# A change to a kernel

A Trainium2 kernel in raw Bass. Each change is traced through the code before it is run; then its result is given, and at the end why.

## The inputs

From the reference program:

~~~python
D_MODEL = 1024
BATCH = 1
SEQ = 512
DEPTH = 2
DEC_BATCH = 8
DEC_SEQ = 16
PAST_LEN = 1024
CHUNK = 64
N_MIXERS = 2
N_ATTN = (DEPTH + 1) // 2
N_GMLP = DEPTH // 2
N_HEADS = 8
HEAD_DIM = D_MODEL // N_HEADS
N_KV_HEADS = 2
ROPE_FRAC_DIV = 4
ROPE_THETA = 500000.0
N_IDX_HEADS = 8
IDX_DIM = 64
TOPK_MAX = 256
Q_BLOCK = 128
O_Q = N_HEADS * HEAD_DIM
O_K = O_Q + N_KV_HEADS * HEAD_DIM
O_V = O_K + N_KV_HEADS * HEAD_DIM
O_QI = O_V + N_IDX_HEADS * IDX_DIM
O_KI = O_QI + IDX_DIM
ATTN_PROJ = O_KI + N_IDX_HEADS
D_GM = D_MODEL
GM_GROUPS = 8
GM_CHUNK = 128
D_FF = 2816
CONV_W = 3
PLE_DIM = 256
EPS = 1e-6
NEG_INF = -1e30
kernel_name = 'hybrid_dsa_gmlp_streaming_step'
_drawn_inputs = setup_inputs
def setup_inputs(seed: int = 0) -> dict:
    key = jax.random.key(seed)
    ks = jax.random.split(key, 32)
    f32 = jnp.float32
    def nrm(k, shape, scale):
        return jax.random.normal(k, shape, f32) * scale
    def gain(k, shape):
        return 1.0 + 0.05 * jax.random.normal(k, shape, f32)
    return {
        'x_prompt': nrm(ks[0], (BATCH, SEQ, D_MODEL), 1.0),
        'x_sample': nrm(ks[1], (DEC_BATCH, DEC_SEQ, D_MODEL), 1.0),
        'cache_k': nrm(ks[2], (N_ATTN, DEC_BATCH, PAST_LEN, N_KV_HEADS, HEAD_DIM), 1.0),
        'cache_v': nrm(ks[3], (N_ATTN, DEC_BATCH, PAST_LEN, N_KV_HEADS, HEAD_DIM), 1.0),
        'cache_kidx': nrm(ks[4], (N_ATTN, DEC_BATCH, PAST_LEN, IDX_DIM), 1.0),
        'state_ffn_conv': nrm(ks[5], (DEPTH, DEC_BATCH, CONV_W - 1, 2 * D_FF), 1.0),
        'p_prompt': nrm(ks[6], (DEPTH, BATCH, SEQ, PLE_DIM), 1.0),
        'p_sample': nrm(ks[7], (DEPTH, DEC_BATCH, DEC_SEQ, PLE_DIM), 1.0),
        'norm_mix': gain(ks[8], (DEPTH, D_MODEL)),
        'attn_w_in': nrm(ks[9], (N_ATTN, D_MODEL, ATTN_PROJ), D_MODEL ** -0.5),
        'attn_q_norm': gain(ks[10], (N_ATTN, HEAD_DIM)),
        'attn_k_norm': gain(ks[11], (N_ATTN, HEAD_DIM)),
        'attn_w_out': nrm(ks[12], (N_ATTN, N_HEADS * HEAD_DIM, D_MODEL), (N_HEADS * HEAD_DIM) ** -0.5),
        'gmlp_w_in': nrm(ks[13], (N_GMLP, D_MODEL, 2 * D_GM), D_MODEL ** -0.5),
        'gmlp_v_norm': gain(ks[14], (N_GMLP, D_GM)),
        'gmlp_w_spatial': nrm(ks[15], (N_GMLP, GM_GROUPS, GM_CHUNK, GM_CHUNK), GM_CHUNK ** -0.5),
        'gmlp_b_spatial': gain(ks[16], (N_GMLP, GM_GROUPS, GM_CHUNK)),
        'gmlp_w_out': nrm(ks[17], (N_GMLP, D_GM, D_MODEL), D_GM ** -0.5),
        'norm_ffn': gain(ks[18], (DEPTH, D_MODEL)),
        'ffn_w_up': nrm(ks[19], (DEPTH, D_MODEL, 2 * D_FF), D_MODEL ** -0.5),
        'ffn_conv_w': nrm(ks[20], (DEPTH, CONV_W, 2 * D_FF), CONV_W ** -0.5),
        'ffn_conv_b': nrm(ks[21], (DEPTH, 2 * D_FF), 0.01),
        'ffn_w_down': nrm(ks[22], (DEPTH, D_FF, D_MODEL), D_FF ** -0.5),
        'norm_ple': gain(ks[23], (DEPTH, D_MODEL)),
        'ple_w_gate': nrm(ks[24], (DEPTH, D_MODEL, D_MODEL), D_MODEL ** -0.5),
        'ple_w_proj': nrm(ks[25], (DEPTH, PLE_DIM, D_MODEL), PLE_DIM ** -0.5),
    }
def setup_inputs(seed=0):
    import zlib
    import numpy as np
    out = dict(_drawn_inputs(seed))
    spreads = {}
    factors = {'attn_q_norm': 6.177, 'ffn_conv_b': 6.374, 'norm_ple': 5.291, 'gmlp_b_spatial': 2.678}
    for name, (base, spread) in spreads.items():
        noise = np.random.default_rng([zlib.crc32(name.encode()), seed]).standard_normal(out[name].shape)
        drawn = base * np.exp(spread * noise) if base else spread * noise
        out[name] = __import__('jax').numpy.asarray(drawn.astype(out[name].dtype))
    for name, factor in factors.items():
        out[name] = (out[name] * factor).astype(out[name].dtype)
    return out
~~~

## The kernel

This version passes the check below. Parts that the changes do not touch are left out, as marked.

~~~python
from contextlib import ExitStack
import concourse.bass as bass
from concourse import mybir
F32, F32R, BF16 = mybir.dt.float32, mybir.dt.float32r, mybir.dt.bfloat16
ACT = mybir.ActivationFunctionType
ALU = mybir.AluOpType
AX = mybir.AxisListType.X
P = 128
D = 1024
KC = D // P
TP, NB, TQ = 512, 8, 16
TS = NB * TQ
T = TP + TS
TT = T // P
PAST = 1024
KEYS = PAST + TQ
H, G, R = 8, 2, 4
HI = 8
DI = 64
# ... lines 20 to 23 left out
WU = 256
CONV_ROOM = 7424
EPS = 1e-6
SCALE = float(P) ** -0.5
NEG = -1e30
# ... lines 29 to 36 stand in the diff
def counts(keys):
    return {k: n + 1 for n, k in enumerate(keys)}
def phases():
    out = [("qkv", [KC] * 9), ("attn_out", [KC] * 4)]
# ... lines 41 to 47 left out
PH = phases()
UNITS = [(name, i, k) for name, ks in PH for i, k in enumerate(ks)]
# ... lines 50 to 58 stand in the diff
for _k, _w in zip(UNITS, WIDTH):
    OFFSET.append(OFFSET[-1] + P * _k[2] * _w)
OPERANDS = ["mix0", "attn", "ffn0", "ple0", "mix1", "gate", "ffn1", "ple1"]
NORMS = ["mix0", "ffn0", "ple0", "mix1", "ffn1", "ple1"]
def bass_hybrid_step(nc, weights, xT_in, pT_in, gains_in, qkgain_in, rope_in, ident_in, onehot_in, qeq_in,
                     keyT_in, val_in, kidxT_in, pastT_in, convw_in, vgain_in, spat_in, spat_s_in, sbias_in,
                     yT_out, k_out, v_out, ki_out, gv_out, conv_out):
    with ExitStack() as ctx:
        def sb(name, shape, dt=F32, stack=ctx):
            return stack.enter_context(nc.sbuf_tensor(name, shape, dt))
        def sem(name):
            return ctx.enter_context(nc.semaphore(name))
        with ExitStack() as ix:
            kidx_b = [sb(f"kidx_b{i}", [P, KEYS], F32, ix) for i in range(2)]
            score_s = sb("score_s", [P, KEYS], F32, ix)
            w_sel = sb("w_sel", [P, 4, 2, 2 * TQ], F32, ix)
            bias_s = sb("bias_s", [P, KEYS], BF16, ix)
            w_rows = sb("w_rows", [P, P], F32, ix)
            relu_last = sb("relu_last", [P, KEYS], F32, ix)
            qeq = sb("qeq", [P, TQ], F32, ix)
            found = sb("found", [P, 8], F32, ix)
            guess = sb("guess", [P, 2], mybir.dt.int32, ix)
        xT = sb("xT", [P, KC, T])
        w_raw = [sb(f"w_raw{i}", [P, KC * WU]) for i in range(2)]
# ... lines 83 to 88 stand in the diff
        inv_rms = sb("inv_rms", [P, T])
        ident = sb("ident", [P, P])
# ... lines 91 to 97 left out
        rcol = sb("rcol", [P, 8, TT])
        warm = sb("warm", [P, 1])
        at = ExitStack()
        qT = sb("qT", [P, H, T], F32, at)
        kT = sb("kT", [P, G, T], F32, at)
        vtok = sb("vtok", [P, TT, G * P], F32, at)
        qiT = sb("qiT", [P, HI // 2, TP], F32, at)
# ... lines 105 to 117 left out
        rope = sb("rope", [P, TT, 48], F32, pj)
        qkgain = sb("qkgain", [P, 2, P], F32, pj)
        hstat = sb("hstat", [P, 3, TT * 2], F32, pj)
        rope_q = sb("rope_q", [P, 4, TT, 16], F32, pj)
        q_scale = sb("q_scale", [P, 1], F32, pj)
        score_p = [None] + [sb(f"score_p{j}", [P, (j + 1) * P], F32, pj) for j in range(1, 4)]
        relu_p = [sb(f"relu_p{i}", [P, TP], F32, pj) for i in range(2)]
        best = sb("best", [P, 4, 8], F32, pj)
        pj.close()
        ad = ExitStack()
        key_b = [sb(f"key_b{i}", [P, G, KEYS], F32, ad) for i in range(KV)]
        val_b = [sb(f"val_b{i}", [P, 9, G * P], F32, ad) for i in range(KV)]
        bias_p = [sb(f"bias_p{j}", [P, (j + 1) * P], BF16, ad) for j in range(4)]
        onehot = sb("onehot", [P, NB * P], BF16, ad)
        probs = [sb(f"probs{i}", [P, KEYS], F32, ad) for i in range(2)]
# ... lines 133 to 140 stand in the diff
            sb("before_proj", [P, 8, T], F32, over)
            proj = sb("proj", [P, KC, T], F32, over)
# ... lines 143 to 149 left out
        w_hi_1 = sb("w_hi_1", [P, KC * WU], F32R)
        w_lo_1 = sb("w_lo_1", [P, KC * WU], F32R)
# ... lines 152 to 172 left out
        def w_hi(u):
            return slots_hi[u >= BASE["attn_out"]][u % 2]
        def w_lo(u):
            return slots_lo[u >= BASE["attn_out"]][u % 2]
        psum = ctx.enter_context(nc.psum_tensor("psum", [P, 8, 512], F32))
        flat = psum[:, :, :].rearrange("p b c -> p (b c)")
        NU = len(UNITS)
        FIRST = {name: BASE[name] for name, _ in PH}
        LAST = {name: BASE[name] + len(ks) - 1 for name, ks in PH}
        by_pool = [KI]
# ... lines 183 to 190 left out
        w_hi_ready, n_w_hi_ready = sem("w_hi_ready"), counts(range(NU))
        s_w0, w0_hi, w0_lo = sem("s_w0"), sem("w0_hi"), sem("w0_lo")
        w_lo_ready, n_w_lo_ready = sem("w_lo_ready"), counts([u for u in range(NU) if u not in by_pool])
        w_lo_pool, n_w_lo_pool = sem("w_lo_pool"), counts(by_pool)
# ... lines 195 to 202 left out
        squared, n_squared = sem("squared"), counts(norm_keys)
# ... lines 204 to 215 left out
        row_sum, n_row_sum = sem("row_sum"), counts(row_norms)
        row_rms, n_row_rms = sem("row_rms"), counts(row_norms)
# ... lines 218 to 225 stand in the diff
        s_kout = sem("s_kout")
        s_vout = sem("s_vout")
        s_kiout = sem("s_kiout")
        idx_s = [(m, c, r) for m in range(NB // 2) for c in range(3) for r in range(2)]
# ... lines 230 to 236 stand in the diff
        s_kidx = [sem("s_kidx0"), sem("s_kidx1")]
        kidx_new, n_kidx_new = sem("kidx_new"), counts(range(NB // 2))
        s_qeq, s_onehot = sem("s_qeq"), sem("s_onehot")
        rope_q_ready, q_scale_ready = sem("rope_q_ready"), sem("q_scale_ready")
        s_xr = sem("s_xr")
        pool_zero, n_pool_zero = sem("pool_zero"), counts(["w_sel"])
        w_rows_ready, n_w_rows_ready = sem("w_rows_ready"), counts([0])
        w_rows_turned, n_w_rows_turned = sem("w_rows_turned"), counts([0])
        w_sel_ready, n_w_sel_ready = sem("w_sel_ready"), counts([0])
# ... lines 246 to 252 left out
        S0, S1 = H, H + NB
# ... lines 254 to 270 left out
        v_sq, n_v_sq = sem("v_sq"), counts(range(TT))
        v_rms, n_v_rms = sem("v_rms"), counts([0])
        v_norm, n_v_norm = sem("v_norm"), counts(range(TT))
# ... lines 274 to 304 left out
        def f32(ap):
            return ap.bitcast(F32)
# ... lines 307 to 310 left out
        def after_projection(eng):
            eng.wait_ge(free_act, n_free_act[LAST["qkv"], 1])
            eng.wait_ge(turned_out, len(n_turned_out))
            eng.wait_ge(s_kout, 32)
        def lower_part(eng, u):
            if u in by_pool:
                eng.wait_ge(w_lo_pool, n_w_lo_pool[u])
# ... lines 318 to 320 left out
        def _(sp):
            def load_unit(u):
# ... lines 323 to 325 left out
                sp.dma_start(w_raw[u % 2][:, 0:n // P],
                             weights[OFFSET[u]:OFFSET[u + 1]].rearrange("(p c) -> p c", p=P)).then_inc(w_loaded[u % 2], 16)
# ... lines 328 to 330 left out
            sp.dma_start(w_raw[0][:, 0:half], first[:, 0:half]).then_inc(s_w0, 16)
            sp.dma_start(xT[:, 1:2, :], xT_in[:, 1:2, :]).then_inc(s_x[1], 16)
            sp.dma_start(w_raw[0][:, half:], first[:, half:]).then_inc(w_loaded[0], 16)
# ... lines 334 to 359 left out
            for b in range(NB):
                if b >= KV:
                    sp.wait_ge(logits, n_logits[S0 + b - KV])
# ... lines 363 to 365 left out
                if b < KV:
                    sp.dma_start(val_b[b][:, 0:8, :], val_in[b]).then_inc(s_val[b], 16)
                    sp.dma_start(val_b[b][0:TQ, 8, :], vtok[TQ * b:TQ * b + TQ, TT - 1, :]).then_inc(s_val[b], 16)
# ... lines 369 to 396 left out
                done = first_ple + 5
            for n in range(KC):
# ... lines 399 to 405 stand in the diff
                if c == 0:
                    pe.wait_ge(s_kidx[m % 2], 32 * (m // 2 + 1))
                    pe.wait_ge(kidx_new, n_kidx_new[m])
                if m or c:
                    pe.wait_ge(relu_s_act, n_relu_s_act[divmod(3 * m + c - 1, 3)])
                    pe.wait_ge(relu_s_dve, n_relu_s_dve[divmod(3 * m + c - 1, 3)])
                for r in range(2):
                    rows = slice(DI * r, DI * r + DI)
                    pe.matmul(psum[:, r, 0:w], qi_two[rows, m, :], kidx_b[m % 2][rows, k0:k0 + w],
                              start=True, stop=True).then_inc(idx_s_ready, 1)
            def sel(m, c, k0, w):
                if m == c == 0:
                    pe.wait_ge(w_sel_ready, n_w_sel_ready[0])
                pe.wait_ge(relu_s_act, n_relu_s_act[m, c])
                pe.wait_ge(relu_s_dve, n_relu_s_dve[m, c])
                for r in range(2):
                    k = m // 2 + 2 * r
                    last = pe.matmul(psum[32 * k:32 * k + 32, 4 + c, 0:w], w_sel[:, k, m % 2, :],
                                     relu_s[m % 2][r][:, k0:k0 + w], start=(m % 2 == 0), stop=(m % 2 == 1))
                if c == 2:
                    last.then_inc(sel_done, 1)
            def head_pair(n):
                if n:
                    pe.wait_ge(relu_p_ready, n_relu_p_ready[2 * n - 1])
                for half in range(2):
                    j, h = idx_p[2 * n + half]
# ... lines 432 to 443 stand in the diff
            after_projection(pe)
            def scores(s):
                kind, a, h = att[s]
                if kind == "p":
                    if S1 <= s < S1 + 3:
                        pe.wait_ge(exp_done, n_exp_done[S1 - 1])
                    elif s >= 3:
# ... lines 451 to 454 left out
                    pe.matmul(psum[:, s % 3, 0:w], ident_b[:, :], bias_p[a][:, :], start=True, stop=False)
                    pe.matmul(psum[:, s % 3, 0:w], qT[:, h, P * a:P * a + P], kT[:, h // R, 0:w],
# ... lines 457 to 507 left out
            def turn_rows(s):
                pe.wait_ge(o_scaled, n_o_scaled[s])
                pe.transpose(psum[:, 6 + s % 2, P:2 * P], o_row[s % 2][:, :], ident[:, :]).then_inc(o_turned, 1)
# ... lines 511 to 521 left out
        def _(pe):
# ... lines 523 to 554 left out
            def product_a(u, hi, lo, ready=None):
# ... lines 556 to 560 left out
                for j, tiles in enumerate((range(4), (4,))):
                    free(u, j)
                    if u == INDEX_AFTER + 1 and j:
                        pe.wait_ge(relu_p_ready, len(n_relu_p_ready))
# ... lines 565 to 625 left out
            def row_stats(norm):
                pe.wait_ge(summed, n_summed[norm, KC - 1])
                for i in range(2):
                    last = pe.matmul(psum[:, 6 + i, 0:T // 2], ones[:, :], square_sum[:, i * T // 2:(i + 1) * T // 2],
                                     start=True, stop=True)
                last.then_inc(row_sum, 1)
            def col_stats(norm):
                pe.wait_ge(summed, n_summed[norm, KC - 1])
                for t in range(TT):
                    last = pe.matmul(psum[:, 5, t:t + 1], square_sum[:, P * t:P * t + P], ones[:, 0:1],
                                     start=True, stop=True)
                last.then_inc(col_sum, 1)
            def turn(i, e):
                if (i, e) not in n_turned:
                    return
                pe.wait_ge(z_done, n_z_done[i])
                before = [k for k in n_turned if k[1] == e and k[0] < i]
# ... lines 643 to 654 stand in the diff
                last.then_inc(turned, 1)
            def extra(u, j):
                name, i, _ = UNITS[u]
                if name == "qkv" and i == j == 0:
                    pe.wait_ge(s_const, 16 * 5)
                    pe.wait_ge(s_const_pool, 2)
                    pe.transpose(psum[:, 5, P:2 * P], qkgain[:, 0, :], ident[:, :])
                    col_stats("mix0")
                if name == "qkv" and i == KI + 1 and j == 0:
                    turn(KI, 0)
# ... lines 665 to 671 stand in the diff
                    col_stats("mix1")
                    row_stats("mix1")
# ... lines 674 to 681 left out
            def mix(n):
# ... lines 683 to 688 left out
                for t in range(TT):
# ... lines 690 to 695 left out
            for i in range(9):
                if i == KI:
                    product_ki(i, a_hi_0, a_lo_0)
# ... lines 699 to 705 stand in the diff
            for l in range(2):
                if l:
# ... lines 708 to 719 left out
                                  (lambda k: pe.wait_ge(h_lo, n_h_lo[l, off_part[q] + k])) if i == 0 else None)
                product_proj(FIRST[f"ple{l}"], l)
# ... lines 722 to 728 stand in the diff
                    if c == 0 and m >= 2:
# ... lines 730 to 742 stand in the diff
            act.activation(score_s[:, :], flat[:, 2048:2048 + KEYS], ACT.Identity, bias=found[:, 0:1]).then_inc(score_taken, 1)
        def attention_act(act, split_hi):
            after_projection(act)
            def turn_out_probs(s):
# ... lines 747 to 750 left out
                if kind == "p":
                    w = a + 1
                    src = psum[:, 3 + s % 3, 0:P * w].rearrange("p (i r) -> p i r", r=P)
# ... lines 754 to 757 left out
            def take_out(s):
                kind, a, h = att[s]
                act.wait_ge(out_ready, n_out_ready[s])
                if kind == "s" and a + KV < NB:
                    b = a + KV
                    act.dma_start(val_b[b % KV][:, 0:8, :], val_in[b]).then_inc(s_val[b % KV], 16)
                    act.dma_start(val_b[b % KV][0:TQ, 8, :], vtok[TQ * b:TQ * b + TQ, TT - 1, :]).then_inc(s_val[b % KV], 16)
                o = psum[:, 6 + s % 2, 0:P]
                act.wait_ge(sum_inverse, n_sum_inverse[s])
                act.activation(o_row[s % 2][:, :], o, ACT.Copy, scale=stat[:, 3, s:s + 1]).then_inc(o_scaled, 1)
# ... lines 768 to 794 left out
        def gated_mlp_act(act, split_hi, root_col, root_row, operand_hi, square_x):
# ... lines 796 to 817 left out
            act.activation(rcol[:, 6, :], rcol[:, 5, :], ACT.Sqrt, bias=eps[:, 0:1], scale=1.0 / D).then_inc(v_rms, 1)
# ... lines 819 to 838 left out
        def _(act):
# ... lines 840 to 842 left out
            def split_hi(u):
# ... lines 844 to 849 left out
                act.activation(w_hi(u)[:, 0:n], w_raw[u % 2][:, 0:n], ACT.Copy).then_inc(w_hi_ready, 1)
# ... lines 851 to 858 left out
            def root_row(norm):
                act.wait_ge(row_sum, n_row_sum[norm])
                act.activation(rms[:, :].rearrange("p (a t) -> p a t", a=2), psum[:, 6:8, 0:T // 2], ACT.Sqrt,
                               bias=eps[:, 0:1], scale=1.0 / D).then_inc(row_rms, 1)
# ... lines 863 to 866 left out
            for n in range(KC):
                act.wait_ge(x_load[n], 16)
                operand_hi("mix0", n, a_hi_0, xT[:, n, :], 0)
                if n == 0:
                    act.wait_ge(s_w0, 16)
                    act.activation(w_hi(0)[:, 0:WU * KC // 2], w_raw[0][:, 0:WU * KC // 2], ACT.Copy).then_inc(w0_hi, 1)
                if n == 1:
                    act.wait_ge(w_loaded[0], 16)
                    act.activation(w_hi(0)[:, WU * KC // 2:], w_raw[0][:, WU * KC // 2:], ACT.Copy)\
                       .then_inc(w_hi_ready, 1)
# ... lines 877 to 893 left out
            def project(i):
# ... lines 895 to 900 left out
                if 2 <= i < V:
                    act.wait_ge(turned, n_turned[i - 2, 0 if i - 2 == KI else 1])
                if i == KI + 2:
                    act.wait_ge(s_kiout, 32)
                if i == KI:
                    act.wait_ge(product, n_product[i, 0])
                    act.activation(halves(z_ki[0:WKI, :]), psum[0:WKI, 0:2, 0:T // 2], ACT.Copy).then_inc(free_act, 1)
                    act.wait_ge(product, n_product[i, 1])
                    for t in range(TT):
                        last = act.activation(dst[:, t, 0:WKI], psum[:, 2, WKI * t:WKI * t + WKI], ACT.Copy,
                                              scale=rcol[:, 4, t:t + 1])
                    last.then_inc(free_act, 1)
                    turn_out(i - 1, 0)
                    turn_out(i - 1, 1)
                    return
                for j, tiles in enumerate((range(4), (4,))):
                    act.wait_ge(product, n_product[i, j])
                    for t in tiles:
                        last = act.activation(dst[:, t, :],
                                              psum[:, 2 * j + t % 4 // 2, WU * (t % 2):WU * (t % 2) + WU],
                                              ACT.Copy, scale=rcol[:, 4, t:t + 1])
# ... lines 922 to 928 stand in the diff
                        act.wait_ge(free_act, n_free_act[i, j])
                        head_squares(i, tiles)
# ... lines 931 to 937 stand in the diff
                        for h in range(2):
                            zh = z[i % 2][:, t, P * h:P * h + P]
                            last = act.activation(zh, zh, ACT.Copy, scale=hstat[:, 2, 2 * t + h:2 * t + h + 1])
                    last.then_inc(head_normed, 1)
            def turn_out(i, e):
                if (i, e) in n_turned:
                    act.wait_ge(turned, n_turned[i, e])
                    src = flat[:, 2048 + 1024 * e:2048 + 1024 * e + T]
                    if Q <= i < KU:
                        h = 2 * (i - Q) + e
                        if h == 0:
                            act.wait_ge(q_scale_ready, 1)
                        act.activation(qT[:, h, 0:TP], src[:, 0:TP], ACT.Copy, scale=q_scale[:, 0:1])
                        last = act.activation(q_smp[:, :, TQ * h:TQ * h + TQ], seqs(src[:, TP:T]), ACT.Copy,
# ... lines 952 to 959 stand in the diff
                            for r in range(2):
                                last = act.activation(qi_two[DI * r:DI * r + DI, :, c:c + TQ],
                                                      src[a:a + DI, TP + 64 * r:TP + 64 * r + 64]
                                                      .rearrange("p (m q) -> p m q", q=TQ), ACT.Copy)
                    else:
                        last = act.activation(kiT[:, :], src, ACT.Copy)
                    last.then_inc(turned_out, 1)
# ... lines 967 to 973 stand in the diff
            for n in range(KC):
# ... lines 975 to 1052 left out
        def search(dve, link, bits):
            for bit in bits:
                if bit == 30:
                    dve.wait_ge(score_taken, n_score_taken[0])
                dve.tensor_scalar(bias_s[:, :], score_s[:, :], f32(guess[:, 0:1]), 0.0, ALU.is_ge, ALU.add,
                                  accum_out=found[:, 1:2]).then_inc(counted, 1)
                dve.wait_ge(counted, n_counted[bit])
                link(dve.tensor_scalar(guess[:, 1:2], found[:, 1:2], TOPK_S - 0.5, float(1 << bit), ALU.is_lt, ALU.mult))
                if bit:
                    link(dve.scalar_tensor_tensor(out=guess[:, 0:1], in0=guess[:, 1:2], scalar=1 << (bit - 1),
                                                  in1=guess[:, 0:1], op0=ALU.bitwise_xor, op1=ALU.bitwise_xor))
# ... lines 1064 to 1078 stand in the diff
                link(dve.tensor_scalar(bias_p[j][:, :], score_p[j][:, :], TAKEN / 2, NEG, ALU.is_gt, ALU.mult))
                dve.memset(bias_p[j][0:64, P * j + 64:P * j + P], NEG).then_inc(bias_ready, 1)
            def inverse_sum(s):
                dve.wait_ge(exp_done, n_exp_done[s])
                dve.reciprocal(stat[:, 3, s:s + 1], stat[:, 2, s:s + 1]).then_inc(sum_inverse, 1)
            def row_max(s):
                if s:
                    inverse_sum(s - 1)
                kind, a, h = att[s]
                src = psum[:, s % 3, 0:P * (a + 1)] if kind == "p" else flat[:, 0:KEYS]
                dve.wait_ge(logits, n_logits[s])
                dve.tensor_reduce(stat[:, 1, s:s + 1], src, AX, ALU.max, negate=True).then_inc(neg_max, 1)
            link(dve.memset(bias_p[0][:, :], 0.0))
            dve.memset(bias_p[0][0:64, 64:P], NEG).then_inc(bias_ready, 1)
            row_max(0)
# ... lines 1094 to 1101 stand in the diff
                for _ in range(2):
                    find([1, 2])
# ... lines 1104 to 1108 left out
            for s in range(S1, NA):
                row_max(s)
# ... lines 1111 to 1121 left out
        def _(dve):
            links = [0]
            def link(ins):
                links[0] += 1
                ins.then_inc(chain, 1)
                dve.wait_ge(chain, links[0])
            def split_lo(u):
                if u >= NU:
                    return
                n = (OFFSET[u + 1] - OFFSET[u]) // P
                dve.wait_ge(w_hi_ready, n_w_hi_ready[u])
                dve.tensor_tensor(w_lo(u)[:, 0:n], w_raw[u % 2][:, 0:n], f32(w_hi(u)[:, 0:n]), ALU.subtract)\
                   .then_inc(w_lo_ready, 1)
            def operand_lo(stage, n, hi, lo, src, gain=None):
                dve.wait_ge(op_hi, n_op_hi[stage, n])
                dve.scalar_tensor_tensor(out=lo[:, n, :], in0=src, scalar=1.0 if gain is None else gains[:, gain, n:n + 1],
                                         in1=f32(hi[:, n, :]), op0=ALU.mult, op1=ALU.subtract).then_inc(op_lo, 1)
            def inverse_col(norm):
                dve.wait_ge(col_sum, n_col_sum[norm])
                dve.tensor_scalar(rcol[:, 0, :], psum[:, 5, 0:TT], 1.0 / D, EPS, ALU.mult, ALU.add).then_inc(col_ms, 1)
# ... lines 1142 to 1146 left out
                dve.tensor_tensor(rcol[:, 4, :], rcol[:, 2, :], rcol[:, 3, :], ALU.mult).then_inc(col_inv, 1)
# ... lines 1148 to 1158 left out
            for n in range(KC):
# ... lines 1160 to 1163 left out
                if n == 0:
                    dve.wait_ge(w0_hi, 1)
                    dve.tensor_tensor(w_lo(0)[:, 0:WU * KC // 2], w_raw[0][:, 0:WU * KC // 2],
                                      f32(w_hi(0)[:, 0:WU * KC // 2]), ALU.subtract).then_inc(w0_lo, 1)
                if n == 1:
# ... lines 1169 to 1175 stand in the diff
                zv = zz[:, :, 0:heads * width].rearrange("p t (h d) -> p t h d", d=width)
                x1, x2 = zv[:, :, :, 0:half], zv[:, :, :, half:2 * half]
                n = heads * half
                tmp = [zs[:, :, m * 64:m * 64 + n].rearrange("p t (h d) -> p t h d", d=half) for m in range(4)]
                cos = rope[:, :, tab:tab + half].unsqueeze(2).broadcast_to([P, TT, heads, half])
                sin = rope[:, :, tab + half:tab + 2 * half].unsqueeze(2).broadcast_to([P, TT, heads, half])
                cos1 = cos2 = cos
                sin1 = sin2 = sin
                if tables is not None:
                    cos1, sin2, cos2, sin1 = [tables[:, m].unsqueeze(2).broadcast_to([P, TT, heads, half]) for m in range(4)]
                dve.tensor_tensor(tmp[0], x1, cos1, ALU.mult)
                dve.tensor_tensor(tmp[1], x2, sin2, ALU.mult)
                dve.tensor_tensor(tmp[2], x2, cos2, ALU.mult)
                link(dve.tensor_tensor(tmp[3], x1, sin1, ALU.mult))
                dve.tensor_tensor(x1, tmp[0], tmp[1], ALU.subtract)
# ... lines 1191 to 1199 left out
            def sum_heads(n):
                j, h = idx_p[n]
                dve.wait_ge(relu_p_ready, n_relu_p_ready[n])
                w = P * (j + 1)
                src, acc, wcol = relu_p[n % 2][:, 0:w], score_p[j][:, :], wi[:, j, h:h + 1]
                if h == 0:
                    ins = dve.tensor_scalar(acc, src, wcol, None, ALU.mult)
                else:
                    dve.wait_ge(summed_heads, n_summed_heads[n - 1])
                    ins = dve.scalar_tensor_tensor(out=acc, in0=src, scalar=wcol, in1=acc, op0=ALU.mult, op1=ALU.add)
                ins.then_inc(summed_heads, 1)
                if h == HI - 1:
                    dve.wait_ge(summed_heads, n_summed_heads[n])
                    link(dve.memset(score_p[j][0:64, P * j + 64:P * j + P], NEG))
            def project(i):
# ... lines 1215 to 1221 left out
                if i == INDEX_AFTER:
                    dve.wait_ge(w_rows_turned, n_w_rows_turned[0])
                    dve.wait_ge(pool_zero, n_pool_zero["w_sel"])
                    for par in range(2):
                        last = dve.tensor_copy(w_sel[:, :, par, TQ * par:TQ * par + TQ],
                                               psum[:, 7, 0:P].rearrange("p (k e q) -> p k e q", e=2, q=TQ)[:, :, par, :])
                    last.then_inc(w_sel_ready, 1)
                left = 31 - sum(sum(BITS[k]) for k in BITS if k < i)
                early, late = BITS.get(i, (0, 0))
                search(dve, link, range(left - 1, left - 1 - early, -1))
                left -= early
                if i == V:
                    return
                if i:
                    dve.wait_ge(z_done, n_z_done[i - 1])
# ... lines 1237 to 1261 stand in the diff
                    link(rotate(zz, 1, DI, 8, 32))
                    dve.tensor_copy(zz[:, :, DI:2 * DI], zz[:, :, 0:DI]).then_inc(z_done, 1)
                    dve.wait_ge(s_qeq, 16)
                    for par in range(2):
                        last = dve.tensor_tensor(w_rows[:, 64 * par:64 * par + 64].rearrange("p (h q) -> p h q", q=TQ),
                                                 qeq[:, :].unsqueeze(1).broadcast_to([P, 4, TQ]),
                                                 wi[:, TT - 1, :].rearrange("p (h e) -> p e h", e=2)[:, par, :].unsqueeze(2).broadcast_to([P, 4, TQ]),
# ... lines 1269 to 1274 stand in the diff
                        if c == 0 and m >= 2:
# ... lines 1276 to 1283 stand in the diff
            for i in range(9):
                project(i)
                if i == INDEX_AFTER:
                    index_dve()
            after_projection(dve)
            attention_dve(dve, link, split_lo, find, mark)
# ... lines 1290 to 1297 left out
            for i in range(4):
                split_lo(FIRST["attn_out"] + i + 1)
# ... lines 1300 to 1303 left out
            for l in range(2):
                if l:
# ... lines 1306 to 1313 left out
                    for t in range(TT):
                        dve.scalar_tensor_tensor(out=v_tok[:, t, :], in0=v_tok[:, t, :], scalar=rcol[:, 7, t:t + 1],
                                                 in1=vgain[:, :], op0=ALU.mult, op1=ALU.mult).then_inc(v_norm, 1)
                    for i in range(4):
                        u = FIRST["gmlp_u"] + i
                        split_lo(u + 1)
                        for j in range(2):
# ... lines 1321 to 1336 left out
                            dve.tensor_tensor(u_act[:, :], u_act[:, :], mixed[:, :], ALU.mult).then_inc(gated, 1)
# ... lines 1338 to 1344 left out
                for q, np_ in enumerate(PARTS):
                    for i in range(np_):
# ... lines 1347 to 1355 left out
                        for j in range(2):
                            dve.wait_ge(product, n_product[u, j])
                            dve.tensor_tensor(halves(ci[j][:, 2:2 + TP]), bank2(j, 256), halves(inv_rms[:, 0:TP]), ALU.mult)
                            dve.tensor_tensor(padded18(ci[j]), seqs(psum[:, 2 * j + 1, 256:384]), seqs(inv_rms[:, TP:T]),
                                              ALU.mult).then_inc(free_dve, 1)
                        for j in range(2):
# ... lines 1362 to 1365 left out
                            dve.scalar_tensor_tensor(out=co[j][:, :], in0=ci[j][:, 0:CW], scalar=convw[:, l, ch, 0:1],
                                                     in1=co[j][:, :], op0=ALU.mult, op1=ALU.add).then_inc(conv_done, 1)
# ... lines 1368 to 1375 left out
                        dve.tensor_tensor(g_lo[:, i, :], hidden[:, :], f32(g_hi[:, i, :]), ALU.subtract).then_inc(h_lo, 1)
# ... lines 1377 to 1418 left out
        def gated_mlp_pool(pool):
            for n in range(KC):
# ... lines 1421 to 1423 left out
                if n == 0:
                    pool.wait_ge(v_norm, len(n_v_norm))
                    pool.dma_start(gv_out, v_tok[:, TT - 1, :]).then_inc(s_gv, 16)
        @block.gpsimd
        def _(pool):
            pool.memset(ones[:, :], 1.0).then_inc(s_const_pool, 1)
            pool.memset(eps[:, :], EPS).then_inc(s_const_pool, 1)
            def add_squares(norm):
                for n in range(KC):
# ... lines 1433 to 1442 left out
                                pool.wait_ge(col_sum, n_col_sum[NORMS[i - 1]])
                        ins = pool.tensor_copy(square_sum[:, :], square[:, k % 2, :])
# ... lines 1445 to 1450 stand in the diff
                pool.tensor_tensor(rope_q[:, m], rope[:, :, tab:tab + 16],
                                   qkgain[:, 0, 16 * half:16 * half + 16].unsqueeze(1).broadcast_to([P, TT, 16]), ALU.mult)\
                    .then_inc(rope_q_ready, 1)
# ... lines 1454 to 1468 stand in the diff
                for r in range(2):
                    rows, c = slice(DI * r, DI * r + DI), TP + TQ * (m + 4 * r)
                    ins = pool.tensor_copy(kidx_b[m % 2][rows, PAST:KEYS], kiT[rows, c:c + TQ])
                ins.then_inc(kidx_new, 1)
            pool.wait_ge(z_done, n_z_done[KU])
            pool.dma_start(k_out[0:TP].rearrange("(t p) c -> p t c", p=P), z[KU % 2][:, 0:4, :]).then_inc(s_kout, 16)
            pool.dma_start(k_out[TP:T], z[KU % 2][:, 4, :]).then_inc(s_kout, 16)
            pool.wait_ge(free_act, n_free_act[V, 1])
# ... lines 1477 to 1479 left out
            for b in range(NB):
                if b >= KV:
                    pool.wait_ge(logits, n_logits[S0 + b - KV])
                pool.tensor_copy(key_b[b % KV][:, :, PAST:KEYS], kT[:, :, TP + TQ * b:TP + TQ * b + TQ]).then_inc(key_new, 1)
# ... lines 1484 to 1576 left out
    data = {
        "weights": weights,
        "xT": chunked(both(a["x_prompt"], a["x_sample"])),
        "pT": np.stack([chunked(both(a["p_prompt"][l], a["p_sample"][l])) for l in range(2)], axis=1),
        "gains": gains.reshape(6, KC, P).transpose(2, 0, 1),
        "qkgain": np.broadcast_to(np.stack([a["attn_q_norm"][0], a["attn_k_norm"][0]])[None], (P, 2, P)),
# ... lines 1583 to 1617 left out
~~~

## The check

Each version is built for the chip and then run in the instruction-level simulator with its race detector on. The run must end, and the outputs must be finite and agree with the reference within bounds. A version can fail by a data race, a semaphore race, a deadlock, NaN or inf, wrong values, a read of memory that it has not written, or a refusal by the build. The simulator fills memory that was never written with NaN and refuses most reads of bytes that still belong to an earlier tile.

## Change 1, to the kernel above

~~~diff
--- before.py
+++ after.py
@@ -29,8 +29,8 @@
 TAKEN = -3e38
 TOPK_P, TOPK_S = 128, 256
 KV = 3
-BITS = {4: (4, 2), 5: (4, 2), 6: (4, 2), 7: (3, 2), 8: (3, 0)}
-LATE_BITS = 5
+BITS = {3: (3, 2), 4: (4, 2), 5: (4, 2), 6: (4, 2), 7: (4, 0), 8: (2, 0)}
+LATE_BITS = 2
 ZQ, ZK, ZV, ZQI, ZKI, ZW, ZEND = 0, 1024, 1280, 1536, 2048, 2112, 2120
 PADW = 2 + TP + NB * (2 + TQ) + 16
 CW = TP + NB * (2 + TQ)
@@ -50,9 +50,9 @@
 BASE = {}
 for _n, (_name, _i, _k) in enumerate(UNITS):
     BASE.setdefault(_name, _n)
-KI, Q, KU, V = 2, 3, 7, 8
-ZSTART = [ZQI, ZQI + WU, ZKI, ZQ, ZQ + WU, ZQ + 2 * WU, ZQ + 3 * WU, ZK, ZV]
-INDEX_AFTER = 3
+QI, KI, Q, KU, V = (0, 2), 1, 3, 7, 8
+ZSTART = [ZQI, ZKI, ZQI + WU, ZQ, ZQ + WU, ZQ + 2 * WU, ZQ + 3 * WU, ZK, ZV]
+INDEX_AFTER = 2
 WKI = ZEND - ZKI
 WIDTH = [D if k == PC else WKI if (name, i) == ("qkv", KI) else WU for name, i, k in UNITS]
 OFFSET = [0]
@@ -83,6 +83,7 @@
         with ExitStack() as ix:
             relu_all = [sb(f"relu_s{i}", [P, KEYS], F32, ix) for i in range(3)] + [relu_last]
             relu_s = [relu_all[0:2], relu_all[2:4]]
+            found_eq, found_rank = relu_all[0:2]
         square = sb("square", [P, 2, T])
         square_sum = sb("square_sum", [P, T])
         rms = sb("rms", [P, T])
@@ -133,8 +134,6 @@
         probsT = [sb(f"probsT{i}", [P, 9, P], F32, ad) for i in range(2)]
         o_row = [sb(f"o_row{i}", [P, P], F32, ad) for i in range(2)]
         stat = sb("stat", [P, 4, 40], F32, ad)
-        found_rank = sb("found_rank", [P, KEYS], F32, ad)
-        found_eq = sb("found_eq", [P, KEYS], F32, ad)
         ad.close()
         at.close()
         with ExitStack() as over:
@@ -218,8 +217,8 @@
         chain = sem("dve_chain")
         head_sum = sem("head_sum")
         head_rms, n_head_rms = sem("head_rms"), counts(range(Q, V))
-        head_inv, n_head_inv = sem("head_inv"), counts(range(Q + 1, V))
-        head_normed, n_head_normed = sem("head_normed"), counts(range(Q + 1, V))
+        head_inv, n_head_inv = sem("head_inv"), counts(range(Q, V))
+        head_normed, n_head_normed = sem("head_normed"), counts(range(Q, V))
         z_done, n_z_done = sem("z_done"), counts(range(V))
         turned, n_turned = sem("turned"), counts([(i, e) for i in range(V) for e in range(1 if i == KI else 2)])
         turned_out, n_turned_out = sem("turned_out"), counts(list(n_turned))
@@ -230,7 +229,8 @@
         idx_s_ready, n_idx_s_ready = sem("idx_s_ready"), counts(idx_s)
         relu_s_act, n_relu_s_act = sem("relu_s_act"), counts([(m, c) for m, c, r in idx_s if r == 0])
         relu_s_dve, n_relu_s_dve = sem("relu_s_dve"), counts([(m, c) for m, c, r in idx_s if r == 1])
-        idx_p = [(j, h) for j in (3, 2, 1) for h in range(HI)]
+        idx_p = [(j, h) for h0 in (0, 4) for j in (3, 2, 1) for h in range(h0, h0 + 4)]
+        PAIRS_AHEAD = 4
         idx_p_ready, n_idx_p_ready = sem("idx_p_ready"), counts(range(len(idx_p)))
         relu_p_ready, n_relu_p_ready = sem("relu_p_ready"), counts(range(len(idx_p)))
         summed_heads, n_summed_heads = sem("summed_heads"), counts(range(len(idx_p)))
@@ -399,7 +399,7 @@
                 sp.wait_ge(x_ready, n_x_ready["out", n])
                 sp.dma_start(yT_out[:, n, :], xT[:, n, :]).then_inc(s_y, 16)
             sp.wait_ge(s_y, 16 * KC)
-        def index_pe(pe):
+        def index_pe(pe, turn):
             pe.wait_ge(free_act, n_free_act[INDEX_AFTER, 1])
             pe.wait_ge(turned_out, n_turned_out[KI, 0])
             def samples(m, c, k0, w):
@@ -432,12 +432,19 @@
                     rows, w = slice(DI * half, DI * half + DI), P * (j + 1)
                     pe.matmul(psum[:, 2 + half, 0:w], qiT[rows, h // 2, P * j:P * j + P],
                               kiT[rows, 0:w], start=True, stop=True).then_inc(idx_p_ready, 1)
+            for n in range(PAIRS_AHEAD):
+                head_pair(n)
+                if n == 1:
+                    turn(INDEX_AFTER, 0)
+                    turn(INDEX_AFTER, 1)
+            pe.wait_ge(turned_out, n_turned_out[INDEX_AFTER, 1])
             for m in range(NB // 2):
                 for c, (k0, w) in enumerate(chunks(KEYS)):
                     samples(m, c, k0, w)
                     if m:
                         sel(m - 1, c, k0, w)
-                    head_pair(3 * m + c)
+                    if c:
+                        head_pair(PAIRS_AHEAD + 2 * m + c - 1)
             for c, (k0, w) in enumerate(chunks(KEYS)):
                 sel(NB // 2 - 1, c, k0, w)
         def attention_pe(pe):
@@ -643,12 +650,12 @@
                 if i == e == 0:
                     pe.wait_ge(col_ms, n_col_ms["mix0"])
                     pe.wait_ge(q_scale_ready, 1)
-                elif i == INDEX_AFTER:
-                    if e:
-                        pe.wait_ge(relu_p_ready, len(n_relu_p_ready))
+                elif i == INDEX_AFTER + 1:
                     pe.wait_ge(score_taken, n_score_taken[0])
                 elif before:
                     pe.wait_ge(turned_out, n_turned_out[before[-1]])
+                if i == INDEX_AFTER and e:
+                    pe.wait_ge(w_sel_ready, n_w_sel_ready[0])
                 for t in range(TT):
                     o = 2048 + 1024 * e + P * t
                     last = pe.transpose(flat[:, o:o + P], z[i % 2][:, t, P * e:P * e + P], ident[:, :])
@@ -665,7 +672,7 @@
                     pe.wait_ge(w_rows_ready, n_w_rows_ready[0])
                     pe.wait_ge(turned_out, n_turned_out[KI - 1, 1])
                     pe.transpose(psum[:, 7, 0:P], w_rows[:, :], ident[:, :]).then_inc(w_rows_turned, 1)
-                elif name == "qkv" and i and i != KI + 1 and j:
+                elif name == "qkv" and i and i not in (KI + 1, INDEX_AFTER + 1) and j == (i < V):
                     turn(i - 1, 0)
                     turn(i - 1, 1)
                 if name == "gmlp_v" and i == 0 and j == 0:
@@ -699,7 +706,7 @@
                 else:
                     product_a(i, a_hi_0, a_lo_0, operand("mix0") if i == 0 else None)
                 if i == INDEX_AFTER:
-                    index_pe(pe)
+                    index_pe(pe, turn)
             attention_pe(pe)
             for i in range(4):
                 product_b(FIRST["attn_out"] + i, a_hi, a_lo, T // 2, operand("attn") if i == 0 else None)
@@ -722,7 +729,20 @@
                 row_stats(f"ple{l}")
                 for i in range(4):
                     product_b(FIRST[f"ple{l}"] + 1 + i, a_hi, a_lo, T // 2, operand(f"ple{l}") if i == 0 else None)
-        def index_act(act, take_scores):
+        def index_act(act, turn_out, take_scores):
+            def relu_pair(i):
+                for n in (2 * i, 2 * i + 1):
+                    act.wait_ge(idx_p_ready, n_idx_p_ready[n])
+                    if n >= 2:
+                        act.wait_ge(summed_heads, n_summed_heads[n - 2])
+                    w_p = P * (idx_p[n][0] + 1)
+                    act.activation(relu_p[n % 2][:, 0:w_p], psum[:, 2 + n % 2, 0:w_p], ACT.Relu, scale=DI ** -0.5)\
+                       .then_inc(relu_p_ready, 1)
+            for i in range(PAIRS_AHEAD):
+                if i == 2:
+                    turn_out(INDEX_AFTER, 0)
+                    turn_out(INDEX_AFTER, 1)
+                relu_pair(i)
             for m in range(NB // 2):
                 for c, (k0, w) in enumerate(chunks(KEYS)):
                     act.wait_ge(idx_s_ready, n_idx_s_ready[m, c, 0])
@@ -730,13 +750,8 @@
                         act.wait_ge(sel_done, n_sel_done[m - 2])
                     act.activation(relu_s[m % 2][0][:, k0:k0 + w], psum[:, 0, 0:w], ACT.Relu,
                                    scale=DI ** -0.5).then_inc(relu_s_act, 1)
-                    for n in (6 * m + 2 * c, 6 * m + 2 * c + 1):
-                        act.wait_ge(idx_p_ready, n_idx_p_ready[n])
-                        if n >= 2:
-                            act.wait_ge(summed_heads, n_summed_heads[n - 2])
-                        w_p = P * (idx_p[n][0] + 1)
-                        act.activation(relu_p[n % 2][:, 0:w_p], psum[:, 2 + n % 2, 0:w_p], ACT.Relu, scale=DI ** -0.5)\
-                           .then_inc(relu_p_ready, 1)
+                    if c:
+                        relu_pair(PAIRS_AHEAD + 2 * m + c - 1)
             take_scores()
         def take_scores_act(act):
             act.wait_ge(score_min, n_score_min[0])
@@ -922,7 +937,7 @@
                     last.then_inc(free_act, 1)
                     if i == KI + 1 and j == 0:
                         turn_out(KI, 0)
-                    if i != KI + 1 and j:
+                    if i not in (KI + 1, INDEX_AFTER + 1) and j == (i < V):
                         turn_out(i - 1, 0)
                         turn_out(i - 1, 1)
                     if Q <= i < V:
@@ -931,7 +946,7 @@
                 if Q <= i < V:
                     act.activation(hstat[:, 1, :], hstat[:, 0, :], ACT.Sqrt, bias=eps[:, 0:1], scale=1.0 / P)\
                        .then_inc(head_rms, 1)
-                if Q < i < V:
+                if Q <= i < V:
                     act.wait_ge(head_sum, heads_summed[0])
                     act.wait_ge(head_inv, n_head_inv[i])
                     for t in range(TT):
@@ -952,8 +967,8 @@
                                               scale=q_scale[:, 0:1])
                     elif i == KU:
                         last = act.activation(kT[:, e, :], src, ACT.Copy)
-                    elif i < KI:
-                        pair = 2 * i + e
+                    elif i in QI:
+                        pair = i + e
                         act.activation(qiT[:, pair, :], src[:, 0:TP], ACT.Copy)
                         for half in range(2):
                             a, c = DI * half, DI * half + TQ * pair
@@ -967,7 +982,7 @@
             for i in range(9):
                 project(i)
                 if i == INDEX_AFTER:
-                    index_act(act, lambda: take_scores_act(act))
+                    index_act(act, turn_out, lambda: take_scores_act(act))
             attention_act(act, split_hi)
             act.wait_ge(out_taken, len(n_out_taken))
             act.wait_ge(s_vout, 32)
@@ -1064,15 +1079,18 @@
                 else:
                     link(dve.tensor_tensor(guess[:, 0:1], guess[:, 0:1], guess[:, 1:2], ALU.bitwise_xor))
         def attention_dve(dve, link, split_lo, find, mark):
-            def hide_samples():
-                last = f32(guess[:, 0:1])
+            last = f32(guess[:, 0:1])
+            def count_above():
                 dve.tensor_scalar(found_eq[:, :], score_s[:, :], last, None, ALU.is_equal)
                 link(dve.tensor_scalar(bias_s[:, :], score_s[:, :], last, 0.0, ALU.is_gt, ALU.add,
                                        accum_out=found[:, 2:3]))
+            def rank_equal():
                 dve.tensor_tensor_scan(found_rank[:, :], found_eq[:, :], found_eq[:, :], 0.0, ALU.add, ALU.bypass)
                 link(dve.tensor_scalar(found[:, 3:4], found[:, 2:3], -1.0, float(TOPK_S), ALU.mult, ALU.add))
+            def take_equal():
                 link(dve.scalar_tensor_tensor(out=found_eq[:, :], in0=found_rank[:, :], scalar=found[:, 3:4],
                                               in1=found_eq[:, :], op0=ALU.is_le, op1=ALU.mult))
+            def hide_samples():
                 link(dve.tensor_tensor(found_eq[:, :], found_eq[:, :], bias_s[:, :], ALU.add))
                 dve.tensor_scalar(bias_s[:, :], found_eq[:, :], 0.5, NEG, ALU.is_lt, ALU.mult).then_inc(bias_ready, 1)
             def hide(j):
@@ -1094,8 +1112,14 @@
             for bit in range(LATE_BITS - 1, -1, -1):
                 search(dve, link, [bit])
                 row_max(LATE_BITS - bit)
+            count_above()
+            row_max(LATE_BITS + 1)
+            rank_equal()
+            row_max(LATE_BITS + 2)
+            take_equal()
+            row_max(LATE_BITS + 3)
             hide_samples()
-            for s in range(LATE_BITS + 1, S0):
+            for s in range(LATE_BITS + 4, S0):
                 row_max(s)
             for s in range(S0, S1):
                 row_max(s)
@@ -1169,7 +1193,6 @@
                     dve.wait_ge(w_hi_ready, n_w_hi_ready[0])
                     dve.tensor_tensor(w_lo(0)[:, WU * KC // 2:], w_raw[0][:, WU * KC // 2:],
                                       f32(w_hi(0)[:, WU * KC // 2:]), ALU.subtract).then_inc(w_lo_ready, 1)
-            split_lo(1)
             add_square(KC - 2)
             add_square(KC - 1)
             def rotate(zz, heads, width, half, tab, tables=None):
@@ -1237,25 +1260,20 @@
                 zz = z[i % 2]
                 if Q <= i:
                     zh = zz[:, :, :].rearrange("p t (h d) -> p (t h) d", d=P)
-                    inverse = hstat[:, 2, :].unsqueeze(2).broadcast_to([P, 2 * TT, P])
                     dve.wait_ge(head_rms, n_head_rms[i])
-                    if i == Q:
-                        link(dve.reciprocal(hstat[:, 2, :], hstat[:, 1, :]))
-                    else:
-                        dve.reciprocal(hstat[:, 2, :], hstat[:, 1, :]).then_inc(head_inv, 1)
-                        search(dve, link, range(left - 1, left - 1 - late, -1))
-                        dve.wait_ge(head_normed, n_head_normed[i])
+                    dve.reciprocal(hstat[:, 2, :], hstat[:, 1, :]).then_inc(head_inv, 1)
+                    search(dve, link, range(left - 1, left - 1 - late, -1))
+                    dve.wait_ge(head_normed, n_head_normed[i])
                     if i == KU:
                         link(dve.tensor_tensor(zh, zh, qkgain[:, 1, :].unsqueeze(1).broadcast_to([P, 2 * TT, P]), ALU.mult))
                         rotate(zz, 2, P, 16, 0).then_inc(z_done, 1)
                         return
                     if i == Q:
-                        link(dve.tensor_tensor(zh, zh, inverse, ALU.mult))
                         dve.wait_ge(rope_q_ready, 4)
                     rotate(zz, 2, P, 16, 0, rope_q).then_inc(z_done, 1)
                     return
                 dve.wait_ge(free_act, n_free_act[i, 1])
-                if i < KI:
+                if i in QI:
                     rotate(zz, 4, DI, 8, 32).then_inc(z_done, 1)
                 else:
                     link(dve.tensor_scalar(wi[:, :, :], zz[:, :, DI:DI + HI], float(HI) ** -0.5, None, ALU.mult))
@@ -1269,6 +1287,8 @@
                                                  ALU.mult)
                     last.then_inc(w_rows_ready, 1)
             def index_dve():
+                for n in range(2 * PAIRS_AHEAD):
+                    sum_heads(n)
                 for m in range(NB // 2):
                     for c, (k0, w) in enumerate(chunks(KEYS)):
                         dve.wait_ge(idx_s_ready, n_idx_s_ready[m, c, 1])
@@ -1276,8 +1296,10 @@
                             dve.wait_ge(sel_done, n_sel_done[m - 2])
                         dve.tensor_scalar(relu_s[m % 2][1][:, k0:k0 + w], psum[:, 1, 0:w],
                                           DI ** -0.5, 0.0, ALU.mult, ALU.max).then_inc(relu_s_dve, 1)
-                        sum_heads(6 * m + 2 * c)
-                        sum_heads(6 * m + 2 * c + 1)
+                        if c:
+                            i = PAIRS_AHEAD + 2 * m + c - 1
+                            sum_heads(2 * i)
+                            sum_heads(2 * i + 1)
                 dve.wait_ge(sel_done, len(n_sel_done))
                 dve.tensor_reduce(found[:, 0:1], flat[:, 2048:2048 + KEYS], AX, ALU.min, negate=True).then_inc(score_min, 1)
                 link(dve.memset(guess[:, 0:1], 1 << 30))
@@ -1445,6 +1467,11 @@
                     else:
                         ins = pool.tensor_tensor(square_sum[:, :], square_sum[:, :], square[:, k % 2, :], ALU.add)
                     ins.then_inc(summed, 1)
+            for u in by_pool:
+                n = (OFFSET[u + 1] - OFFSET[u]) // P
+                pool.wait_ge(w_hi_ready, n_w_hi_ready[u])
+                pool.tensor_tensor(w_lo(u)[:, 0:n], w_raw[u % 2][:, 0:n], f32(w_hi(u)[:, 0:n]), ALU.subtract)\
+                    .then_inc(w_lo_pool, 1)
             pool.wait_ge(s_const, 16 * 4)
             pool.wait_ge(s_gain, 16)
             for m, (tab, half) in enumerate(((0, 0), (16, 1), (0, 1), (16, 0))):
@@ -1454,15 +1481,11 @@
             pool.wait_ge(op_lo, n_op_lo["mix0", KC - 1])
             pool.wait_ge(squared, n_squared["mix0", KC - 1])
             pool.memset(w_sel[:, :, :, :], 0.0).then_inc(pool_zero, 1)
-            for u in by_pool:
-                n = (OFFSET[u + 1] - OFFSET[u]) // P
-                pool.wait_ge(w_hi_ready, n_w_hi_ready[u])
-                pool.tensor_tensor(w_lo(u)[:, 0:n], w_raw[u % 2][:, 0:n], f32(w_hi(u)[:, 0:n]), ALU.subtract)\
-                    .then_inc(w_lo_pool, 1)
             pool.wait_ge(z_done, n_z_done[KI])
             pool.dma_start(ki_out[0:TP].rearrange("(t p) c -> p t c", p=P), z[KI % 2][:, 0:4, 0:DI]).then_inc(s_kiout, 16)
             pool.dma_start(ki_out[TP:T], z[KI % 2][:, 4, 0:DI]).then_inc(s_kiout, 16)
             pool.wait_ge(turned_out, n_turned_out[KI, 0])
+            pool.wait_ge(rope_q_ready, 4)
             for m in range(NB // 2):
                 if m >= 2:
                     pool.wait_ge(idx_s_ready, n_idx_s_ready[m - 2, 2, 1])
~~~

### Trace

1. Hunks in order.
- `BITS`, `LATE_BITS = 2`: the search bits start in unit 3.
- Unit order becomes QI0, KI, QI1, Q..., with `KI = 1` and `INDEX_AFTER = 2`. `w_raw`, `z`, `w_hi` and `w_lo` slots for KI become slot 1.
- `found_eq` and `found_rank` alias `relu_all[0:2]`; their `ad` buffers are removed.
- `head_inv` and `head_normed` gain key Q.
- `idx_p` is reordered, with `PAIRS_AHEAD = 4`.
- `index_pe` issues four pairs first (banks 2, 3), with `turn(2, 0/1)` (banks 4-7) between the second and the third, then the samples.
- `turn`: the `score_taken` wait is now at `INDEX_AFTER + 1`, still i = 3, and a `w_sel_ready` wait is added.
- `extra` and ACT `project`: new conditions for `turn` and `turn_out`.
- `index_act`: `relu_pair`, and `turn_out(2, e)`.
- `turn_out`: `i in QI`, `pair = i + e`.
- `attention_dve`: `hide_samples` is split in four parts.
- DVE: `split_lo(1)` is removed, the Q normalisation moves to ACT, and `index_dve` is reordered.
- Pool: the `by_pool` subtract moves earlier, and a `rope_q_ready` wait is added.

2. Bit count. The sums of `BITS` are 5+6+6+6+4+2 = 29, and 29+2 = 31, which matches `left = 31`. Unit 3 searches bits 30..28 early and 27..26 late. Unit 8 has left = 31-27 = 4 and searches bits 3 and 2; `LATE_BITS` covers 1 and 0. Units 7 and 8 have late 0. Bit 30 in DVE `project(3)` waits on `score_taken`, which ACT raises at the end of `index_act`, after `project(2)`. That needs only `score_min` from `index_dve`, which precedes `project(3)`. `row_max` runs s = 0, then 1-2, then 3, 4, 5, then `range(6, 8)`, so each s appears once.

3. Heads and pairs. `idx_p` positions 0-3 are j3 h0-3, 4-7 are j2 h0-3, 8-11 are j1 h0-3, and 12 onward are h4-7. Pairs 0-3 (n = 0..7) read `qiT[:, 0:2]`, written by `turn_out(0, e)` at pair 0 and 1. These precede `turn_out(KI, 0)` in the KI branch, and `index_pe` waits on `turned_out[KI, 0]`. In the loop, `4 + 2m + c - 1` gives 4, 5 at m = 0 up to 10, 11 at m = 3, so all 12 pairs are covered. Pair 6 first needs `qiT` pair 2, which comes after `pe.wait_ge(turned_out, n_turned_out[INDEX_AFTER, 1])`. That wait also guards `qi_two` for `samples`. In `sum_heads`, h = 4 at n = 12 waits on `summed_heads[11]`, a count beyond n = 3, where that accumulator was last written.

4. Is there a cycle in the index prologue?
- PE issues pair 0, then pair 1, which waits on `relu_p_ready[1]`.
- `turn(2, 0)` waits on `z_done[2]`, and on `turned_out[1, 0]`, since `before` holds (0,0) and (1,0): the last entry is (1,0), already waited on.
- `turn(2, 1)` waits on `turned_out[0, 1]` and `w_sel_ready`.
- ACT `relu_pair(1)` waits on `summed_heads[0]`, which DVE raises after `project(2)`.
- DVE `project(2)` waits on `w_rows_turned`, raised in `extra(2, 0)` during product 2, and on `pool_zero`. It then waits on `z_done[1]` and `free_act[2, 1]`, none of which depends on the index phase.
- ACT `turn_out(2, e)` at i = 2 waits on `turned`, which PE issues before pair 2. PE pair 2 needs only `relu_p_ready[3]`, from ACT pair 1.

The chain is acyclic.

5. Bank 7. `w_rows` is transposed to `psum[:, 7, 0:P]` after `turned_out[0, 1]`. `turn(2, 1)` writes flat 3072..3711, which is bank 6 and bank 7 columns 0:128. The new `w_sel_ready` wait orders it after the DVE copies. `turn(2, 0)` writes banks 4-5, and the DVE copies read bank 7, which is a different bank. `sel` writes banks 4-6 after the `turned_out[2, 1]` wait. `turn(3, e)` waits on `score_taken`, which follows the last readers of banks 4-6. Bank 7 was last read in `turn_out(2, 1)`, already waited on by PE.

6. Order of the counts. PE issues `turn` as follows: (0,0) and (0,1) in `product_ki` (its lines are left out; `extra(1, 1)` fits the condition), (1,0) in `extra(2, 0)`, (2,e) in the index phase, nothing at unit 3, (3,e) at unit 4 with j = 1, and (7,e) at unit 8 with j = 0, since `j == False`. This agrees with the key order of `n_turned`, and ACT uses the same condition.

For i = 8, j = 0, `turn(7)` needs `z_done[7]`. DVE raises it after `head_normed[7]` from ACT `project(7)`, without needing product 8. ACT waits on `product[8, 0]` and then `turned[7, 0]`, and PE reaches both.

7. The `z` slots.
- `project(3)` writes z[1] after `turned[KI, 0]` and `s_kiout >= 32`, since KI + 2 = 3.
- The DVE reads for `w_rows` use `wi`, not z.
- `project(2)` writes z[0] after `turned[0, 1]`.
- V is excluded from the `turned` wait; `dst` is defined in lines left out.

8. Q normalisation. For i = 3 the order is `head_rms`, reciprocal with `head_inv` = 1, ACT scaling with `head_normed` = 1, then the DVE rotate. Both count tables now start at Q. ACT writes `hstat[:, 1]` in unit 4 after its own wait on `head_inv[3]`.

9. Removal of `split_lo(1)`. Unit 1 is `by_pool`, so `n_w_lo_ready` now has no key 1. Keys are 0, 2, 3 and so on, and dropping the call keeps the count right. The `split_lo` calls in DVE `project` are in lines left out. The removed call also carried a DVE wait on `w_hi_ready[1]`; the DVE instructions after it do not read unit 1's data in `w_hi` or `w_raw` slot 1.

10. The moved Pool subtract. It reads `w_raw[1]` and `w_hi(1)` after `w_hi_ready[1]`, and writes `w_lo(1)`, the first use of slot 1. It now precedes the waits on `op_lo["mix0", 7]` and `squared["mix0", 7]`. Could `w_lo` overlap the `ix` block, which those waits guard? That block is allocated first and is aliased by `xT`-independent storage starting at the same base. Correction: `xT = sb(...)` follows the closing of `ix`, so the `ix` buffers overlay `xT` itself. `xT` is 20480 bytes. `kidx_b` takes 8320, `score_s` ends at 12480, `w_sel` ends at 13504, `bias_s` ends at 15584, `w_rows` at 16096 and `relu_last` at 20256. The `w_sel` memset keeps both waits, and `w_lo` is not printed inside that range. Does ACT `split_hi(1)` depend on later Pool work? Its position is left out.

11. The new aliases. `relu_all[0:2]` sit after `w_raw`, in the scope opened at line 83, overlaid by `square`, `square_sum` and `rms`. `relu_s0` covers bytes 0..4159 (`square`), and `relu_s1` covers 4160..8319 (`square`, `square_sum`, `rms`). Their last PE readers are the `sel` calls, and DVE waits on `sel_done` in full in `index_dve`. `count_above` writes all of `found_eq` before `rank_equal` reads it, behind a `link`. The scan writes `found_rank`, a link follows, and `take_equal` reads it. The next writes of `square` (ffn0) follow the attention output, which depends on `bias_ready`; those lines are left out. `bias_s` is rewritten in `count_above` after the linked search of bit 0.

12. Added Pool wait `rope_q_ready >= 4`. The four increments come from earlier Pool instructions, so the wait is reachable. It orders the `rope_q` work before the `kidx_b` copies.

13. Weighing. No printed line shows a certain fault. The riskiest new accesses are `turn(2, 1)` over bank 7, closed by `pe.wait_ge(w_sel_ready, ...)`, and `sel` over banks 4-6, closed by the `turned_out[INDEX_AFTER, 1]` wait. The residual risk is a race in unseen lines around `split_lo` and the aliased buffers. A pass is expected.

Verdict before the run: it passes the check (chance of passing: 62 in 100).

### Result

The version failed with a data race.

~~~text
RaceCondition: Serialization hazard (Pool instruction with Q7 core 4 writing SBUF partitions 64-79 then Pool instruction with Q7 core 0 writing SBUF partitions 64-79): the earlier instruction is Pool instruction #13 and engine Pool is only synchronized with Pool instructions through #12 when the current instruction issues; two Q7 cores both reading, or both writing, the same 16 SBUF partitions at the same time can corrupt data and hang the Pool engine (seen on trn2 hardware). Make the Pool engine wait for the earlier instruction's completion before it issues the current one.
Earlier instruction:
I-16406 :  PL Memset wait:S[squared]>=8 out=[dt.float32@w_sel_set:[[256, 128], [1, 256]]] mode=Const constant=0  update:S[pool_zero]++1
Current instruction:
I-16413 :  PL TensorCopy out=[dt.float32@kidx_b0_set+67584:[[1040, 64], [1, 16]]] in=[dt.float32@kiT_set+41536:[[640, 64], [1, 16]]]  update:S[kidx_new]++1
~~~

## Trying a fix

Pool counts its Q7 cores from an operand's start partition. The full-height `pool.memset(w_sel[:, :, :, :], 0.0)` (#13) writes partitions 64-79 with core 4, while the `kidx_b[m % 2][rows, PAST:KEYS]` copy with r = 1 starts at partition 64 and writes them with core 0. Issue order does not separate those cores. Formerly the `by_pool` subtract followed the memset, and `z_done[KI]` depended on that subtract through `w_lo_pool`, the KI product and its evacuation. Change 1 moved the subtract ahead of the memset, so `z_done[KI]` and `turned_out[KI, 0]` no longer cover it; `rope_q_ready` covers only through #12. A repair needs the memset's own completion before the copies. `pool_zero` counts it, and one wait before the loop keeps the subtract early.

~~~diff
--- before.py
+++ after.py
@@ -1487,4 +1487,5 @@
             pool.wait_ge(turned_out, n_turned_out[KI, 0])
             pool.wait_ge(rope_q_ready, 4)
+            pool.wait_ge(pool_zero, n_pool_zero["w_sel"])
             for m in range(NB // 2):
                 if m >= 2:
~~~

The wait for `pool_zero` at 1 completes #13 before any `kidx_b` copy, for both halves and every m. The memset is an earlier Pool instruction whose own waits do not need the copies, so no cycle arises, and no count or buffer changes. Later full-height Pool copies stay behind `z_done[KU]` and `free_act[V, 1]`, which follow the index phase. What remains is a fault hidden in the reordered index phase or the aliases of `found_eq` and `found_rank`; a pass is more likely. Chance of passing: 84 in 100.

The patched version passed the check.

The run confirms that `pool.wait_ge(pool_zero, n_pool_zero["w_sel"])` closes the hazard and that no second fault shows in the simulator; the patched version was not run on a chip. It cures the fault: the copies now wait for the memset's completion, and the subtract stays early. That `z_done[KI]` formerly depended on the subtract rests on left-out lines, and was stated without "likely". No other printed place needs mending.

## Why change 1 failed

The rule comes from the message, and the Trainium skill, "GPSIMD Engine Reference", agrees that consecutive Pool instructions are no barrier between cores. It holds although the bytes differ. Before the change, the subtract's `w_lo_pool` likely carried the protection, since the call of `lower_part` is left out. On a chip, whether the two cores meet depends on timing; this version was not run on one.

The trace in hindsight. Step 12 stood where the wait is missing and closed with "It orders the `rope_q` work before the `kidx_b` copies." That is true, but the step never looked at the Pool instruction between the two, the `w_sel` memset. A wait by Pool on its own semaphore showed that an ordering inside Pool was at stake.

Step 10 checked the moved subtract only at its new place and noted "The `w_sel` memset keeps both waits". Those waits order what comes before the memset. The step did not ask what the subtract ordered at its old place, where `w_lo_pool` was the only printed increment by a Pool compute instruction between `pool_zero` and `kidx_new`; the two `s_kiout` increments there belong to DMAs.

Step 13 put the remaining risk in "unseen lines" and wrongly expected a pass, while the missing wait stood between printed ones. The bit count of step 2 and the byte offsets of step 10 recount correctly.

To carry over. When a Pool instruction is moved earlier, check which earlier Pool instructions its semaphore covered through other engines. Before a Pool compute instruction, confirm that a wait or an explicit drain covers the completion of every earlier one where both read, or both write, some of the same partitions with different cores, as happens when their operands start at different partitions, whichever of the two starts higher.
